# A change to a kernel

A Trainium2 kernel in raw Bass. Each change is traced through the code before it is run; then its result is given, and at the end why.

## The inputs

From the reference program:

~~~python
D_MODEL = 1024
BATCH = 1
SEQ = 256
DEPTH = 1
PLE_DIM = 256
MOBA_HEADS = 8
MOBA_HEAD_DIM = 64
MOBA_BLOCK = 256
MOBA_TOPK = 3
MOBA_Q_CHUNK = 32
ROPE_THETA = 500000.0
PARTIAL_ROT = MOBA_HEAD_DIM // 4
MOBA_W = MOBA_HEADS * MOBA_HEAD_DIM
MLA_HEADS = 8
MLA_Q_LORA = 512
MLA_KV_LORA = 256
MLA_NOPE = 64
MLA_ROPE = 32
MLA_V = 64
MLA_QK = MLA_NOPE + MLA_ROPE
MLA_ROPE_THETA = 10000.0
ATTN_Q_BLOCK = 128
PEER_HEADS = 8
PEER_N_KEYS = 128
PEER_N_EXPERTS = PEER_N_KEYS * PEER_N_KEYS
PEER_KEY_DIM = 256
PEER_TOPK = 16
PEER_TOKEN_CHUNK = 128
N_BRANCH = 2
IN_SPLITS = [MOBA_W, 2 * MOBA_W, 3 * MOBA_W, 3 * MOBA_W + MLA_Q_LORA,
             3 * MOBA_W + MLA_Q_LORA + MLA_KV_LORA,
             3 * MOBA_W + MLA_Q_LORA + MLA_KV_LORA + MLA_ROPE,
             3 * MOBA_W + MLA_Q_LORA + MLA_KV_LORA + MLA_ROPE + D_MODEL]
IN_COLS = 3 * MOBA_W + MLA_Q_LORA + MLA_KV_LORA + MLA_ROPE + N_BRANCH * D_MODEL
DEEPNORM_ALPHA = (2.0 * DEPTH) ** 0.25
NEG_INF = -1e30
def setup_inputs(seed: int = 0) -> dict:
    key = jax.random.key(seed)
    ks = jax.random.split(key, 24)
    f32 = jnp.float32
    L, D = DEPTH, D_MODEL
    def nrm(k, shape, scale):
        return jax.random.normal(k, shape, f32) * scale
    return {
        "x": nrm(ks[0], (BATCH, SEQ, D), 1.0),
        "p": nrm(ks[1], (DEPTH, BATCH, SEQ, PLE_DIM), 1.0),
        "w_in": nrm(ks[2], (L, D, IN_COLS), D ** -0.5),
        "b_gates": nrm(ks[3], (L, N_BRANCH, D), 0.02),
        "mla_q_norm": 1.0 + nrm(ks[4], (L, MLA_Q_LORA), 0.02),
        "w_q_up": nrm(ks[5], (L, MLA_Q_LORA, MLA_HEADS * MLA_QK), MLA_Q_LORA ** -0.5),
        "mla_kv_norm": 1.0 + nrm(ks[6], (L, MLA_KV_LORA), 0.02),
        "w_kv_up": nrm(ks[7], (L, MLA_KV_LORA, MLA_HEADS * (MLA_NOPE + MLA_V)), MLA_KV_LORA ** -0.5),
        "w_branch_moba": nrm(ks[8], (L, MOBA_W, D), MOBA_W ** -0.5),
        "w_branch_mla": nrm(ks[9], (L, MLA_HEADS * MLA_V, D), (MLA_HEADS * MLA_V) ** -0.5),
        "w_out": nrm(ks[10], (L, D, D), D ** -0.5 * DEEPNORM_BETA),
        "ln1_g": 1.0 + nrm(ks[11], (L, D), 0.02),
        "ln1_b": nrm(ks[12], (L, D), 0.02),
        "peer_w_q": nrm(ks[13], (L, D, PEER_HEADS * PEER_KEY_DIM), D ** -0.5),
        "peer_sub_keys": nrm(ks[14], (L, PEER_HEADS, 2, PEER_N_KEYS, PEER_KEY_DIM // 2), (PEER_KEY_DIM // 2) ** -0.5),
        "peer_u": nrm(ks[15], (L, PEER_N_EXPERTS, D), D ** -0.5),
        "peer_v": nrm(ks[16], (L, PEER_N_EXPERTS, D), DEEPNORM_BETA),
        "w_ple_proj": nrm(ks[17], (L, PLE_DIM, D), PLE_DIM ** -0.5 * DEEPNORM_BETA),
        "w_ple_gate": nrm(ks[18], (L, D, D), D ** -0.5),
        "b_ple_gate": nrm(ks[19], (L, D), 0.02),
        "ln2_g": 1.0 + nrm(ks[20], (L, D), 0.02),
        "ln2_b": nrm(ks[21], (L, D), 0.02),
    }
def setup_inputs(seed=0):
    import zlib
    import numpy as np
    out = dict(_drawn_inputs(seed))
    spreads = {}
    factors = {'b_gates': 8.0,
     'mla_q_norm': 7.383,
     'mla_kv_norm': 5.68,
     'b_ple_gate': 30.446,
     'ln2_g': 8.792,
     'ln2_b': 8.126}
    for name, (base, spread) in spreads.items():
        noise = np.random.default_rng([zlib.crc32(name.encode()), seed]).standard_normal(out[name].shape)
        drawn = base * np.exp(spread * noise) if base else spread * noise
        out[name] = __import__('jax').numpy.asarray(drawn.astype(out[name].dtype))
    for name, factor in factors.items():
        out[name] = (out[name] * factor).astype(out[name].dtype)
    return out
~~~

## The kernel

This version passes the check below. Parts that the changes do not touch are left out, as marked.

~~~python
from contextlib import ExitStack
import numpy as np
import concourse.bass as bass
from concourse import mybir
P = 128
D = 1024
T = 256
NT = T // P
KD = D // P
H = 8
DH = 64
ROT = DH // 4
# ... lines 13 to 19 left out
PH = 8
NK = 128
DKH = 128
HP = 2 * PH
TK = 16
SLOTS = PH * TK
PLE = 256
OHT = 8
# ... lines 28 to 30 left out
AHEAD = 20
# ... lines 32 to 41 left out
AX_X = mybir.AxisListType.X
C_ID, C_MASK, C_IOTA, C_ROPE = 0, P, P + T, 2 * P + T
# ... lines 44 to 47 left out
KB = 1024
class Banks:
    def __init__(self, ctx, nc, psum, order):
        self.psum = psum
        self.full = [ctx.enter_context(nc.semaphore(f"bank_full{b}")) for b in range(8)]
        self.drained = [ctx.enter_context(nc.semaphore(f"bank_drained{b}")) for b in range(8)]
        self.order = order
        self.at = {name: g for g, name in enumerate(order)}
    def fill(self, pe, name):
        g = self.at[name]
        if g >= 8:
            pe.wait_ge(self.drained[g % 8], g // 8)
        return self.psum[g % 8]
    def filled(self, name, last):
        last.then_inc(self.full[self.at[name] % 8], 1)
    def read(self, eng, name):
        g = self.at[name]
        eng.wait_ge(self.full[g % 8], g // 8 + 1)
        return self.psum[g % 8]
    def drain(self, name, last):
        last.then_inc(self.drained[self.at[name] % 8], 1)
    def await_drained(self, eng, name):
        g = self.at[name]
        eng.wait_ge(self.drained[g % 8], g // 8 + 1)
class Steps:
    def __init__(self, ctx, nc, name):
        self.sem = ctx.enter_context(nc.semaphore(name))
        self.n = 0
    def done(self, ins):
        ins.then_inc(self.sem, 1)
        self.n += 1
    def wait(self, eng):
        eng.wait_ge(self.sem, self.n)
def over(eng, lo, hi, step, unroll=4):
    rounds = (hi - lo) // unroll
    if rounds:
        with eng.Fori(0, rounds) as i:
            for r in range(unroll):
                step(i * unroll + (lo + r), lo + r)
    for b in range(lo + rounds * unroll, hi):
        step(b, b)
def group_order():
# ... lines 90 to 99 left out
    o += [("qmT", n, c) for n in range(NT) for c in range(2)]
    o += [("S", h) for h in range(SCORES_AHEAD)]
    for h in range(2 * H):
        o += [("PT", h)]
        if h + SCORES_AHEAD < 2 * H:
            o += [("S", h + SCORES_AHEAD)]
# ... lines 106 to 112 stand in the diff
            o += [("sim", n, hp // 4 - 1) for n in range(NT)]
    o += [("sim", n, 3) for n in range(NT)]
    o += [("slotT", w) for w in range(3)]
    return o
def memory(nc):
    m = {}
    base = -(-nc.sbuf_base // 32) * 32
    def put(name, shape, off, dt=F32):
        size = int(np.prod(shape[1:])) * (2 if dt == BF16 else 4)
        m[name] = nc.alloc_sbuf_tensor_at(name, shape, dt, offset=base + off)
        return off + -(-size // 32) * 32
# ... lines 124 to 142 left out
    assert o <= 196 * KB, o
# ... lines 144 to 147 left out
    put("xT", [P, KD, T], 180 * KB)
    m["qm"] = m["tok"]
    put("yT_hi", [P, 2, W // P, T], 0, F32R)
    put("yT_lo0", [P, W // P, T], 64 * KB, F32R)
    put("yT_lo1", [P, W // P, T], qk + 8 * KB, F32R)
    at = put("wb_hi", [P, 2, 2 * W // P, P], qk + 14 * KB, F32R)
    put("wb_lo", [P, 2, 2 * W // P, P], at, F32R)
    put("mergedT", [P, KD, T], qk)
    put("w_out", [P, KD, D], 16 * KB)
    put("x_tok", [P, NT, D], 48 * KB)
    put("ln1", [P, 2, D], 56 * KB)
    put("h", [P, NT, D], 196 * KB)
    o = put("consts", [P, C_COLS], 204 * KB)
    o = put("cols", [P, B_COLS], o)
# ... lines 162 to 175 stand in the diff
    o = put("cand2", [P, 2, TK * TK], o)
    o = put("eq", [P, 2, SLOTS // 4, TK], o)
    o = put("topv", [P, NT, HP, TK], o)
    o = put("topi", [P, NT, HP, TK], o, U32)
    o = put("topf", [P, NT, HP, TK], o)
    o = put("best", [P, NT, PH, TK], o)
    o = put("bpos", [P, NT, PH, TK], o, U32)
    o = put("bab", [P, 2, SLOTS // 4], o, U32)
    o = put("babf", [P, 2, SLOTS // 4], o)
    o = put("slot", [P, 3, NT, SLOTS], o)
    o = put("ex", [P, NT, PH, TK], o)
    o = put("pstat", [P, 2, NT, PH], o)
    assert o <= 176 * KB, o
    assert AHEAD <= 20
    o = put("gateT", [P, T], 148 * KB)
    o = put("keys", [P, 2, T], o, BF16)
    o = put("iota_t", [P, NK, OHT], o, BF16)
    assert o == 152 * KB, o
    o = put("oh1_plain", [P, 2, NK, OHT], o, BF16)
    o = put("oh1", [P, 2, OHT, NK], o)
    o = put("oh2", [P, 2, OHT, NK], o)
    assert o <= 176 * KB, o
    put("oh2_plain", [P, 2, NK, OHT], 192 * KB, BF16)
    o = put("u_raw", [P, 2, KD, P], 128 * KB)
# ... lines 200 to 224 left out
def rope(nc, dve, steps, src, dst, tmp, table, heads, rot, last):
    half = rot // 2
    cos = table[:, 0:rot].unsqueeze(1).to_broadcast([P, heads, rot])
    sin = table[:, rot:2 * rot].unsqueeze(1).to_broadcast([P, heads, rot])
    a, b = tmp
    steps.done(nc.vector.tensor_tensor(a, src, cos, ALU.mult))
    steps.done(nc.vector.tensor_tensor(b[:, :, 0:half], src[:, :, half:rot], sin[:, :, 0:half], ALU.mult))
    steps.done(nc.vector.tensor_tensor(b[:, :, half:rot], src[:, :, 0:half], sin[:, :, half:rot], ALU.mult))
    steps.wait(dve)
    last.done(nc.vector.tensor_tensor(dst, a, b, ALU.add))
    last.wait(dve)
def half_stats(nc, steps, st, z, c):
    steps.done(nc.vector.bn_stats(st[:, 6 * c:6 * c + 6], z[:, c * 512:(c + 1) * 512]))
def layer_norm(nc, dve, steps, st, z, out, gain, shift, var_ok, std_ok, n, last):
    steps.wait(dve)
    steps.done(nc.vector.bn_aggr(st[:, 12:14], st[:, 0:12]))
    steps.wait(dve)
    nc.vector.tensor_scalar(st[:, 14:15], st[:, 13:14], LN_EPS, None, ALU.add).then_inc(var_ok, 1)
    steps.done(nc.vector.scalar_tensor_tensor(out=z, in0=z, scalar=st[:, 12:13], in1=gain,
                                              op0=ALU.subtract, op1=ALU.mult))
    dve.wait_ge(std_ok, n + 1)
    steps.done(nc.vector.reciprocal(st[:, 16:17], st[:, 15:16]))
    steps.wait(dve)
    for c in range(2):
        half = slice(c * 512, (c + 1) * 512)
# ... lines 250 to 255 stand in the diff
W_WIDTHS = [CHUNK] * (KR0 // CHUNK - 1) + [CHUNK + ROPE] + [CHUNK] * (2 * D // CHUNK)
TOK_CHUNKS = KR0 // CHUNK
GPC = CHUNK // P
CQ_CHUNK = CQ0 // CHUNK
def front(nc, io, m, bank, block_in):
    ident = m["consts"][:, C_ID:C_ID + P]
    tok, small = m["tok"], m["small"]
    n_chunks = len(W_STARTS)
    scales = [DH ** -0.5] * H + [DQK ** -0.5] * H
    ss, rs = small[:, 0:4], small[:, 4:8]
    mx, nmx = small[:, 8:40], small[:, 40:72]
    den, rden = small[:, 72:104], small[:, 104:136]
    st = small[:, 136:160]
    with ExitStack() as ctx:
        def sem(name):
            return ctx.enter_context(nc.semaphore(name))
# ... lines 272 to 274 left out
        w_first_in = [sem(f"w_in_chunk0_half{i}_in") for i in range(2)]
        x_hi_ok, x_lo_ok = sem("x_hi_ready"), sem("x_lo_ready")
        w_first_hi_ok, w_first_ok = sem("w_in_first_hi"), sem("w_in_first_split")
        w_hi_ok, w_ok = sem("w_in_hi_ready"), sem("w_in_split")
        wq_in, wkv_in, wb_in = sem("w_q_up_in"), sem("w_kv_up_in"), sem("w_branch_in")
        wo_in, xt_in, ln_in = sem("w_out_in"), sem("x_rows_in"), sem("ln1_in")
# ... lines 281 to 286 stand in the diff
        qk_roped = Steps(ctx, nc, "qk_roped")
        lora_ready = Steps(ctx, nc, "lora_ready")
        qm_roped = Steps(ctx, nc, "qm_roped")
        nmax = Steps(ctx, nc, "neg_max_ready")
        probs_ok = Steps(ctx, nc, "probs_ready")
        merged_ok = Steps(ctx, nc, "merged_ready")
        h_ok = Steps(ctx, nc, "h_ready")
        block = ctx.enter_context(nc.Block())
        @block.sync
        def _(sp):
            xT = io["xT"].rearrange("(k p) t -> p k t", p=P)
            w_in = io["w_in"].rearrange("(k p) c -> p k c", p=P)
            for i, half in enumerate(HALVES):
                sp.dma_start(m["xT"][:, half], xT[:, half]).then_inc(x_in[i], 16)
                sp.dma_start(m["w_raw"][:, 0, half, 0:CHUNK], w_in[:, half, 0:CHUNK]).then_inc(w_first_in[i], 16)
# ... lines 302 to 326 left out
            for b in range(2):
                sp.dma_start(m["b_raw"][:, b], io["peer_wqT"][b]).then_inc(block_in[b], 16)
        @block.tensor
        def _(pe):
# ... lines 331 to 344 left out
            def turn(name, blocks, width=P):
                ps = bank.fill(pe, name)
                for i, b in enumerate(blocks):
                    last = nc.tensor.transpose(ps[0:width, i * P:(i + 1) * P], b, ident)
                bank.filled(name, last)
# ... lines 350 to 380 left out
            for n in range(NT):
                bank.await_drained(pe, ("cqT", n))
# ... lines 383 to 389 left out
            for n in range(NT):
                bank.await_drained(pe, ("ckvT", n))
# ... lines 392 to 419 left out
            def scores(h):
                if h == 0:
                    for n in range(NT):
                        bank.await_drained(pe, ("qT", n))
                        bank.await_drained(pe, ("kT", n))
                if h == H:
                    bank.await_drained(pe, ("krT",))
                    for g in range(H // 2):
                        bank.await_drained(pe, ("knT", g))
                    for n in range(NT):
                        bank.await_drained(pe, ("vm", n))
                        for c in range(2):
                            bank.await_drained(pe, ("qmT", n, c))
# ... lines 433 to 436 left out
            def values(h):
                bank.await_drained(pe, ("PT", h))
# ... lines 439 to 448 left out
            for h in range(2 * H):
                pe.wait_ge(probs_ok.sem, h + 1)
                pr = m["probs"][:, h % SLOTS_P]
                turn(("PT", h), [pr[:, 0, 0:P], pr[:, 1, 0:P], pr[:, 1, P:T]])
# ... lines 453 to 455 left out
            for h in range(2 * H):
                bank.await_drained(pe, ("Y", h))
            for c in range(KD):
                pe.wait_ge(wb_ok, c + 1)
                ps = bank.fill(pe, ("br", c))
# ... lines 461 to 465 left out
                bank.filled(("br", c), last)
            pe.wait_ge(merged_ok.sem, KD)
            pe.wait_ge(wo_in, 16)
            for n in range(NT):
                for c in range(2):
                    ps = bank.fill(pe, ("mix", n, c))
                    for k in range(KD):
                        last = nc.tensor.matmul(ps[:, :], m["mergedT"][:, k, n * P:(n + 1) * P],
# ... lines 474 to 479 stand in the diff
                bank.drain(name, nc.scalar.activation(dst, src(bank.read(act, name)), ACT.Copy))
            def w_hi(c):
                act.wait_ge(w_in_sem[c % 2], 16 * ((c + 1) // 2))
                if c >= 2:
                    used = c - 2
                    bank.read(act, ("tok", used, NT - 1) if used < TOK_CHUNKS
                              else ("gate", GPC * (used - TOK_CHUNKS) + GPC - 1))
                w = W_WIDTHS[c]
                nc.scalar.activation(m["wi_hi"][:, c % 2, :, 0:w], m["w_raw"][:, c % 2, :, 0:w],
                                     ACT.Copy).then_inc(w_hi_ok, 1)
            for i, half in enumerate(HALVES):
                act.wait_ge(x_in[i], 16)
                nc.scalar.activation(m["x_hi"][:, half], m["xT"][:, half], ACT.Copy).then_inc(x_hi_ok, 1)
                act.wait_ge(w_first_in[i], 16)
                nc.scalar.activation(m["wi_hi"][:, 0, half, 0:CHUNK], m["w_raw"][:, 0, half, 0:CHUNK], ACT.Copy).then_inc(w_first_hi_ok, 1)
# ... lines 495 to 501 left out
            for n in range(NT):
                for c in range(CQ_CHUNK, CQ_CHUNK + 3):
                    bank.await_drained(act, ("tok", c, n))
# ... lines 505 to 513 left out
            def gate(j):
                ps = bank.read(act, ("gate", j))
                bank.drain(("gate", j), nc.scalar.activation(m["sigT"][:, j // KD, j % KD, :], ps[:, 0:T], ACT.Sigmoid,
# ... lines 517 to 550 left out
            def y_hi(h):
                ps = bank.read(act, ("Y", h))
                r = slice(DH * (h % 2), DH * (h % 2) + DH)
                nc.scalar.activation(m["yT_hi"][r, h // H, h % H // 2, :], ps[0:DH, 0:T], ACT.Copy).then_inc(y_hi_ok, 1)
            def wb_hi(c):
                if c == 0:
                    act.wait_ge(wb_in, 32)
                    bank.read(act, ("S", 2 * H - 1))
                if c >= 2:
                    bank.read(act, ("br", c - 2))
                nc.scalar.activation(m["wb_hi"][:, c % 2].rearrange("p (b k) e -> p b k e", b=2),
                                     m["w_br"][:, :, :, c * P:(c + 1) * P], ACT.Copy).then_inc(wb_hi_ok, 1)
            expo(0)
            expo(1)
            for h in range(2 * H):
# ... lines 566 to 570 left out
                    y_hi(h - 2)
                if h >= HEADS_AHEAD:
                    bank.read(act, ("Y", h - HEADS_AHEAD))
                copy_out(("PT", h), m["probsT"][:, h % HEADS_AHEAD].rearrange("p a b -> p (a b)"), lambda ps: ps[:, 0:3 * P])
            y_hi(2 * H - 2)
            y_hi(2 * H - 1)
# ... lines 577 to 585 stand in the diff
            def table(n, rot):
                o = C_ROPE + n * ROPE_W + (0 if rot == ROT else 2 * ROT)
                return m["consts"][:, o:o + 2 * rot]
            def temps(heads, rot):
                return [x[:, 0:heads * rot].rearrange("p (h d) -> p h d", d=rot) for x in tmp]
            def w_lo(c):
                dve.wait_ge(w_hi_ok, c)
                w = W_WIDTHS[c]
                nc.vector.tensor_tensor(m["wi_lo"][:, c % 2, :, 0:w], m["w_raw"][:, c % 2, :, 0:w],
                                        m["wi_hi"][:, c % 2, :, 0:w].bitcast(F32), ALU.subtract).then_inc(w_ok, 1)
            for i, half in enumerate(HALVES):
                dve.wait_ge(x_hi_ok, i + 1)
                nc.vector.tensor_tensor(m["x_lo"][:, half], m["xT"][:, half], m["x_hi"][:, half].bitcast(F32),
                                        ALU.subtract).then_inc(x_lo_ok, 1)
                dve.wait_ge(w_first_hi_ok, i + 1)
                nc.vector.tensor_tensor(m["wi_lo"][:, 0, half, 0:CHUNK], m["w_raw"][:, 0, half, 0:CHUNK],
                                        m["wi_hi"][:, 0, half, 0:CHUNK].bitcast(F32), ALU.subtract).then_inc(w_first_ok, 1)
# ... lines 603 to 606 left out
            for n in range(NT):
                for c in range(V0 // CHUNK):
                    bank.await_drained(dve, ("tok", c, n))
# ... lines 610 to 616 left out
            dv.wait(dve)
            nc.vector.tensor_scalar(ss[:, NT:2 * NT], ss[:, NT:2 * NT], 1.0 / KVLORA, RMS_EPS,
                                    ALU.mult, ALU.add).then_inc(ms_ready, 1)
            dve.wait_ge(root_ready, 1)
            dv.done(nc.vector.reciprocal(rs, rs))
            dv.wait(dve)
            for n in range(NT):
# ... lines 624 to 626 left out
                bank.await_drained(dve, ("tok", TOK_CHUNKS - 1, n))
# ... lines 628 to 630 left out
            for which in ("qT", "kT"):
                for n in range(NT):
                    ps = bank.read(dve, (which, n))
                    bank.drain((which, n), nc.vector.tensor_copy(m[which][:, :, n * P:(n + 1) * P],
# ... lines 635 to 638 left out
            for which, K, col in (("cqT", QLORA // P, B_QN), ("ckvT", KVLORA // P, B_KVN)):
                for n in range(NT):
                    ps = bank.read(dve, (which, n))
                    gain = m["cols"][:, col:col + K].unsqueeze(2).to_broadcast([P, K, P])
                    bank.drain((which, n), nc.vector.tensor_tensor(
# ... lines 644 to 647 left out
            for n in range(NT):
                bank.await_drained(dve, ("qup", n, 0))
                bank.await_drained(dve, ("qup", n, 1))
                qr = m["qm"][:, n, 0:H * DQK].rearrange("p (h d) -> p h d", d=DQK)[:, :, DH:DQK]
                rope(nc, dve, dv, qr, qr, temps(H, ROPE), table(n, ROPE), H, ROPE, qm_roped)
            def mask_max(h):
# ... lines 654 to 663 left out
                bank.drain(("S", h), last)
                bank.await_drained(dve, ("S", h))
                nmax.done(nc.vector.tensor_scalar(nmx[:, 2 * h:2 * h + 2], mx[:, 2 * h:2 * h + 2], -1.0, None, ALU.mult))
            def normalise(h):
                dve.wait_ge(exped, h + 1)
                dv.done(nc.vector.reciprocal(rden[:, 2 * h:2 * h + 2], den[:, 2 * h:2 * h + 2]))
                dv.wait(dve)
# ... lines 671 to 674 left out
            def keep_y(h):
# ... lines 676 to 678 left out
                bank.drain(("Y", h), nc.vector.tensor_tensor(
                    m[f"yT_lo{h // H}"][r, h % H // 2, :], ps[0:DH, 0:T],
                    m["yT_hi"][r, h // H, h % H // 2, :].bitcast(F32), ALU.subtract))
            def wb_lo(c):
                dve.wait_ge(wb_hi_ok, c + 1)
                nc.vector.tensor_tensor(m["wb_lo"][:, c % 2].rearrange("p (b k) e -> p b k e", b=2),
                                        m["w_br"][:, :, :, c * P:(c + 1) * P],
                                        m["wb_hi"][:, c % 2].bitcast(F32).rearrange("p (b k) e -> p b k e", b=2),
                                        ALU.subtract).then_inc(wb_ok, 1)
# ... lines 688 to 699 left out
            for j in range(2 * KD):
                bank.await_drained(dve, ("gate", j))
            for c in range(KD):
                ps = bank.read(dve, ("br", c))
                t = m["probs"][:, c % 2]
                bank.drain(("br", c), nc.vector.tensor_tensor(t, ps[:, :].rearrange("p (b t) -> p b t", b=2),
                                                              m["sigT"][:, :, c, :], ALU.mult))
                if c + 2 < KD:
# ... lines 708 to 713 stand in the diff
                z = m["x_tok"][:, n, :]
                for c in range(2):
                    ps = bank.read(dve, ("mix", n, c))
                    zc = z[:, c * 512:(c + 1) * 512]
                    bank.drain(("mix", n, c), nc.vector.scalar_tensor_tensor(
                        out=zc, in0=zc, scalar=ALPHA, in1=ps[:, :], op0=ALU.mult, op1=ALU.add))
                    bank.await_drained(dve, ("mix", n, c))
# ... lines 721 to 726 stand in the diff
        nc.tensor.matmul(out, w_hi[:, k, :], x_lo[:, k, :], start=False, stop=False)
        last = nc.tensor.matmul(out, w_lo[:, k, :], x_hi[:, k, :], start=False, stop=(k == KD - 1))
    return last
def route(nc, io, m, bank, b_in, v_in):
    consts = m["consts"]
    ident, iota = consts[:, C_ID:C_ID + P], consts[:, C_IOTA:C_IOTA + NK]
    iota16 = consts[:, C_IOTA:C_IOTA + TK]
    GT = 4
    RINGS = 2
    RAW, RING = 2, 4
    BODY = RINGS * OHT
    BANKS = BODY // GT
# ... lines 739 to 751 stand in the diff
        g_free = sem("g_bank_free")
# ... lines 753 to 759 stand in the diff
            def load(src, base):
                def step(b, s):
                    sp.wait_ge(b_ok, b + base + 1)
                    sp.dma_start(m["b_raw"][:, s % RAW], src[bass.ds(b, 1)].rearrange("o p k e -> (o p) k e")
                                 ).then_inc(b_in[s % RAW], 16)
                return step
            over(sp, RAW, 4, load(io["peer_wqT"], 0))
            sp.dma_start(m["subk"][:], io["subkT"].rearrange("h d n -> d h n")).then_inc(subk_in, 16)
            over(sp, 4, HP, load(io["peer_wqT"], 0))
            over(sp, 0, AHEAD, load(io["uT"], HP))
            sp.wait_ge(oh1_ok, T // OHT + RINGS)
            sp.dma_start(m["v_raw"][:, 0], io["v"][0]).then_inc(v_in[0], 16)
        @block.gpsimd
        def _(pool):
            def split_lo(b, s):
                pool.wait_ge(b_hi_ok, b + 1)
# ... lines 776 to 794 stand in the diff
                    pe.wait_ge(subk_in, 16)
                for i in range(4):
                    bank.await_drained(pe, ("pq", 4 * c + i))
                for n in range(NT):
                    ps = bank.fill(pe, ("sim", n, c))
                    for i in range(4):
                        hp = 4 * c + i
                        last = nc.tensor.matmul(ps[:, i * NK:(i + 1) * NK], m["pqT"][:, hp, n * P:(n + 1) * P],
                                                m["subk"][:, hp, :], start=True, stop=True)
                    bank.filled(("sim", n, c), last)
            for hp in range(HP):
                bank.filled(("pq", hp), product(hp, hp, bank.fill(pe, ("pq", hp))[:, 0:T]))
# ... lines 807 to 810 left out
            for n in range(2):
                name = bank.order[spare[n] - 8]
                bank.await_drained(pe, name)
            def activations(b, s):
                pe.wait_ge(a_gelu, b + 1)
                product(b + HP, s, bank.psum[spare[s % 2] % 8][:, 0:T]).then_inc(b_done, 1)
# ... lines 817 to 823 stand in the diff
                bank.filled(("slotT", w), last)
            for w in range(3):
                bank.await_drained(pe, ("slotT", w))
            with pe.Fori(0, T // BODY) as i:
                for g in range(BANKS):
                    pe.wait_ge(g_free, i * BANKS + g + 1)
                    slot, t0 = g * GT // OHT, g * GT % OHT
                    if t0 == 0:
                        pe.wait_ge(oh1_ok, i * RINGS + RINGS + slot + 1)
                        pe.wait_ge(oh_ready, i * RINGS + RINGS + slot + 1)
                    for j in range(GT):
                        last = nc.tensor.matmul(bank.psum[g][:, j * NK:(j + 1) * NK], m["oh2"][:, slot, t0 + j, :],
                                                m["oh1"][:, slot, t0 + j, :], start=True, stop=True)
# ... lines 837 to 843 stand in the diff
                act.wait_ge(b_in[s % RAW], 16 * (b // 2 + 1) if isinstance(b, int) else b * 8 + (16 - 8 * (s % 2)))
                act.wait_ge(b_done, b + 1)
                nc.scalar.activation(m["b_hi"][:, s % RING], m["b_raw"][:, s % RAW], ACT.Copy).then_inc(b_hi_ok, 1)
            def keep_sims(c):
                for n in range(NT):
                    ps = bank.read(act, ("sim", n, c))
# ... lines 850 to 866 stand in the diff
                act.sem_inc(b_done, 1)
                bank.drain(("pq", hp), nc.scalar.activation(m["pqT"][:, hp, :], ps[:, 0:T], ACT.Copy))
                if hp % 4 == 0 and hp:
                    keep_sims(hp // 4 - 1)
            keep_sims(3)
            def gelu(b, s):
                act.wait_ge(b_done, b + HP + 1 + RING)
                nc.scalar.activation(m["ahead"][:, bass.ds(b, 1), :].rearrange("p o t -> p (o t)"),
                                     bank.psum[(len(bank.order) + s % 2) % 8][:, 0:T],
                                     ACT.Gelu).then_inc(a_gelu, 1)
# ... lines 877 to 882 stand in the diff
                bank.await_drained(act, ("slotT", w))
            act.sem_inc(g_free, BANKS)
            act.sem_inc(g_full, BANKS)
            act.sem_inc(oh1_ok, RINGS)
            act.sem_inc(oh_ready, RINGS)
            def widen(j, s):
                act.wait_ge(plain1_ok, j + 1)
                act.wait_ge(g_full, j * (OHT // GT) + OHT // GT)
                nc.scalar.activation(m["oh1"][:, s % RINGS], m["oh1_plain"][:, s % RINGS].rearrange("p k t -> p t k"),
                                     ACT.Copy).then_inc(oh1_ok, 1)
            def store(j, s):
                for g in range(OHT // GT):
                    act.wait_ge(g_full, j * (OHT // GT) + BANKS + g + 1)
                    nc.scalar.activation(m["G"][:, :, bass.ds(j * OHT + GT * g, GT)],
                                         bank.psum[(s % RINGS) * (OHT // GT) + g][:, :].rearrange("p (t i) -> p i t", t=GT),
                                         ACT.Copy).then_inc(g_free, 1)
            last = T // OHT - 1
            widen(0, 0)
            over(act, 0, last, lambda j, s: (widen(j + 1, s + 1), store(j, s)), unroll=RINGS)
            store(last, last)
        @block.vector
        def _(dve):
            def top16(rows):
                for src, _, vals, _ in rows:
                    dv.done(nc.vector.max(vals[:, 0:8], src))
                dv.wait(dve)
                for src, scratch, vals, idx in rows:
                    dv.done(nc.vector.max_index(idx[:, 0:8], vals[:, 0:8], src))
                    dv.done(nc.vector.match_replace(scratch, vals[:, 0:8], src, LOWEST))
                dv.wait(dve)
                for _, scratch, vals, _ in rows:
                    dv.done(nc.vector.max(vals[:, 8:16], scratch))
                dv.wait(dve)
# ... lines 916 to 925 stand in the diff
                    tv, ti, tf = (m[x][:, n, 4 * c:4 * c + 4, :] for x in ("topv", "topi", "topf"))
                    best, bpos = (m[x][:, n, 2 * c:2 * c + 2, :] for x in ("best", "bpos"))
                    top16([(m["sims"][:, n, 4 * c + i, :], m["sims2"][:, i, :], tv[:, i, :], ti[:, i, :])
                           for i in range(4)])
                    dv.done(nc.vector.tensor_copy(tf, ti))
                    tv4 = tv.rearrange("p (h e) k -> p h e k", e=2)
                    dv.done(nc.vector.tensor_tensor(
                        m["cand"][:].rearrange("p h (a b) -> p h a b", a=TK),
                        tv4[:, :, 0, :].unsqueeze(3).to_broadcast([P, 2, TK, TK]),
# ... lines 935 to 968 stand in the diff
            dv.wait(dve)
            slot_ok.done(nc.vector.tensor_tensor(m["slot"][:, 2].rearrange("p n (h k) -> p (n h) k", h=PH), ex,
                                                 inverse.unsqueeze(2).to_broadcast(heads), ALU.mult))
            for w, dst in enumerate((m["keys"][:, 0, :], m["keys"][:, 1, :], m["gateT"][:])):
                ps = bank.read(dve, ("slotT", w))
                bank.drain(("slotT", w), nc.vector.tensor_copy(dst, ps[:, 0:T]))
            for w in range(3):
                bank.await_drained(dve, ("slotT", w))
            rows = [P, NK, OHT]
            with dve.Fori(0, T // BODY) as i:
                for s in range(RINGS):
                    t = bass.ds(i * BODY + s * OHT, OHT)
                    dve.wait_ge(oh_ready, i * RINGS + s + 1)
                    nc.vector.tensor_tensor(m["oh2_plain"][:, s], m["iota_t"][:],
                                            m["keys"][:, 1, t].unsqueeze(1).to_broadcast(rows),
                                            ALU.is_equal).then_inc(plain2_ok, 1)
                    dve.wait_ge(oh1_ok, i * RINGS + s + 1)
                    nc.vector.tensor_tensor(m["oh1_plain"][:, s], m["iota_t"][:],
                                            m["keys"][:, 0, t].unsqueeze(1).to_broadcast(rows),
                                            ALU.is_equal).then_inc(plain1_ok, 1)
                    dve.wait_ge(plain2_ok, i * RINGS + s + 1)
                    dve.wait_ge(g_full, i * BANKS + (s + 1) * (OHT // GT))
                    nc.vector.tensor_tensor(m["oh2"][:, s], m["oh2_plain"][:, s].rearrange("p k t -> p t k"),
                                            m["gateT"][:, t].unsqueeze(2).to_broadcast([P, OHT, NK]),
                                            ALU.mult).then_inc(oh_ready, 1)
def experts(nc, io, m, bank, v_in):
# ... lines 995 to 998 left out
    RING = 2
    RAW_OVER = RING * KD * P // T
    HI_OVER = 2 * RAW_OVER
    with ExitStack() as ctx:
        def sem(name):
            return ctx.enter_context(nc.semaphore(name))
# ... lines 1005 to 1019 left out
        def _(sp):
# ... lines 1021 to 1024 left out
            def load_u(b, s):
                sp.wait_ge(u_ok, b - AHEAD + 1)
# ... lines 1027 to 1035 left out
            sp.sem_inc(gate_in, 16)
# ... lines 1037 to 1051 left out
        def _(pe):
            def activations(b, s):
                pe.wait_ge(u_ok, b - AHEAD + 1 + RING)
                pe.wait_ge(w_ok, b + 1)
                split_product(nc, acts[s % BANKS], m["u_hi"][:, s % RING], m["u_lo"][:, s % RING],
                              m["h_hi"], m["h_lo"]).then_inc(uh_done, 1)
# ... lines 1058 to 1075 left out
        def _(act):
            for free, depth in ((u_ok, RING), (v_ok, RING), (uh_done, RING), (wv_done, RING), (w_ok, BANKS)):
                act.sem_inc(free, depth)
            def u_hi(b, s):
                act.wait_ge(u_in[s % RING], loads(b - AHEAD, s))
                act.wait_ge(uh_done, b - AHEAD + 1)
                nc.scalar.activation(m["u_hi"][:, s % RING], m["u_raw"][:, s % RING], ACT.Copy).then_inc(u_hi_ok, 1)
            def gelu(b, s):
                act.wait_ge(uh_done, b - AHEAD + 1 + RING)
                nc.scalar.activation(acts[s % BANKS], acts[s % BANKS], ACT.Gelu).then_inc(gelu_ok, 1)
            def v_and_w_hi(b, s):
                act.wait_ge(v_in[s % RING], loads(b, s))
                act.wait_ge(wv_done, b + 1)
                nc.scalar.activation(m["v_hi"][:, s % RING], m["v_raw"][:, s % RING], ACT.Copy).then_inc(v_hi_ok, 1)
                act.wait_ge(prod_ok, b + 1)
                nc.scalar.activation(m["w_hi"][:, s % RING], prods[s % BANKS], ACT.Copy).then_inc(w_hi_ok, 1)
# ... lines 1092 to 1100 left out
            with act.Fori(0, KD) as i:
# ... lines 1102 to 1104 left out
                nc.scalar.activation(m["w_g_hi"][:, bass.ds(i, 1), :], m["w_g_raw"][:, bass.ds(i, 1), :],
                                     ACT.Copy).then_inc(gate_hi_ok, 1)
# ... lines 1107 to 1110 left out
        def _(dve):
            def u_lo(b, s):
                dve.wait_ge(u_hi_ok, b - AHEAD + 1)
                dve.wait_ge(uh_done, b - AHEAD + 1)
                nc.vector.tensor_tensor(m["u_lo"][:, s % RING], m["u_raw"][:, s % RING],
                                        m["u_hi"][:, s % RING].bitcast(F32), ALU.subtract).then_inc(u_ok, 1)
            def gated(b, s, a):
                nc.vector.tensor_tensor(prods[s % BANKS], a, m["G"][:, bass.ds(b, 1), :].rearrange("p o t -> p (o t)"),
                                        ALU.mult).then_inc(prod_ok, 1)
            def v_and_w_lo(b, s):
                v = s % RING
                dve.wait_ge(v_hi_ok, b + 1)
                nc.vector.tensor_tensor(m["v_lo"][:, v], m["v_raw"][:, v], m["v_hi"][:, v].bitcast(F32),
                                        ALU.subtract).then_inc(v_ok, 1)
                dve.wait_ge(w_hi_ok, b + 1)
                nc.vector.tensor_tensor(m["w_lo"][:, v], prods[s % BANKS], m["w_hi"][:, v].bitcast(F32),
                                        ALU.subtract).then_inc(w_ok, 1)
# ... lines 1128 to 1130 left out
            def step(b, s):
                dve.wait_ge(gelu_ok, b - AHEAD + 1)
# ... lines 1133 to 1139 left out
            dve.wait_ge(prod_ok, AHEAD)
# ... lines 1141 to 1152 left out
def tail(nc, io, m, bank):
    ident = m["consts"][:, C_ID:C_ID + P]
    st = m["small"][:, 136:160]
    psum = bank.psum
    with ExitStack() as ctx:
        def sem(name):
            return ctx.enter_context(nc.semaphore(name))
# ... lines 1160 to 1164 left out
        dv = Steps(ctx, nc, "tail_dve")
# ... lines 1166 to 1196 left out
        def _(act):
            for j, (n, c) in enumerate(pairs):
                act.wait_ge(rT_full, j + 1)
                nc.scalar.activation(m["rT_hi"][:, 4 * c:4 * c + 4, n * P:(n + 1) * P],
                                     psum[j][:, :].rearrange("p (k t) -> p k t", t=P), ACT.Copy).then_inc(rT_hi_ok, 1)
# ... lines 1202 to 1211 left out
        def _(dve):
# ... lines 1213 to 1216 left out
            for j, (n, c) in enumerate(pairs):
                dve.wait_ge(rT_hi_ok, j + 1)
                hi = m["rT_hi"][:, 4 * c:4 * c + 4, n * P:(n + 1) * P]
                nc.vector.tensor_tensor(m["rT_lo"][:, 4 * c:4 * c + 4, n * P:(n + 1) * P],
                                        psum[j][:, :].rearrange("p (k t) -> p k t", t=P), hi.bitcast(F32),
                                        ALU.subtract).then_inc(rT_lo_ok, 1)
            r_ok.wait(dve)
            for n in range(NT):
                for c in range(2):
# ... lines 1226 to 1233 left out
                    dv.wait(dve)
                    dv.done(nc.vector.tensor_tensor(z, z, m["r"][:, n, halves[c]], ALU.add))
                    dv.wait(dve)
# ... lines 1237 to 1245 left out
def program(nc, io):
    m = memory(nc)
    with ExitStack() as ctx:
        psum = [ctx.enter_context(nc.psum_tensor(f"bank{b}", [P, 512], F32)) for b in range(8)]
        bank = Banks(ctx, nc, psum, group_order())
        b_in = [ctx.enter_context(nc.semaphore(f"block_slot{k}")) for k in range(2)]
        v_in = [ctx.enter_context(nc.semaphore(f"v_slot{k}")) for k in range(2)]
# ... lines 1253 to 1310 left out
~~~

## The check

Each version is built for the chip and then run in the instruction-level simulator with its race detector on. The run must end, and the outputs must be finite and agree with the reference within bounds. A version can fail by a data race, a semaphore race, a deadlock, NaN or inf, wrong values, a read of memory that it has not written, or a refusal by the build. The simulator fills memory that was never written with NaN and refuses most reads of bytes that still belong to an earlier tile.

## Change 1, to the kernel above

~~~diff
--- before.py
+++ after.py
@@ -106,7 +106,7 @@
         o += [("Y", h)]
     o += [("br", c) for c in range(KD)]
     o += [("mix", n, c) for n in range(NT) for c in range(2)]
-    o += [("hT", n, c) for c in range(2) for n in range(NT)]
+    o += [("hT", n, c) for n in range(NT) for c in range(2)]
     for hp in range(HP):
         o += [("pq", hp)]
         if hp % 4 == 0 and hp:
@@ -162,14 +162,14 @@
     o = put("small", [P, 160], o)
     assert base + o <= nc.sbuf_usable_end, o
     put("G", [P, NK, T], 0)
-    o = put("hT", [P, KD, T], 0)
-    o = put("b_raw", [P, 2, KD, P], o)
-    o = put("b_hi", [P, 4, KD, P], o, F32R)
-    o = put("b_lo", [P, 4, KD, P], o, F32R)
+    o = put("b_raw", [P, 2, KD, P], 8 * KB)
     o = put("subk", [P, HP, NK], o)
     o = put("pqT", [P, HP, T], o)
     o = put("sims", [P, NT, HP, NK], o)
     o = put("sims2", [P, 4, NK], o)
+    assert o <= 64 * KB, o
+    o = put("b_hi", [P, 4, KD, P], 64 * KB, F32R)
+    o = put("b_lo", [P, 4, KD, P], o, F32R)
     assert o <= 128 * KB, o
     put("ahead", [P, AHEAD, T], 128 * KB)
     o = put("cand", [P, 2, TK * TK], 152 * KB)
@@ -250,6 +250,7 @@
         last.done(nc.vector.scalar_tensor_tensor(out=out[:, half], in0=z[:, half], scalar=st[:, 16:17],
                                                  in1=shift[:, half], op0=ALU.mult, op1=ALU.add))
     last.wait(dve)
+PAIRS = [(n, c) for n in range(NT) for c in range(2)]
 HALVES = (slice(0, KD // 2), slice(KD // 2, KD))
 QUP = ((0, 5 * DQK), (5 * DQK, H * DQK))
 W_STARTS = list(range(0, KR0, CHUNK)) + list(range(TOK, IN_COLS, CHUNK))
@@ -281,6 +282,7 @@
         ss_ready, root_ready, ms_ready = sem("squares_summed"), sem("root_ready"), sem("mean_square_ready")
         y_hi_ok = sem("y_hi_ready")
         wb_hi_ok, wb_ok = sem("w_branch_hi"), sem("w_branch_split")
+        b_first_hi_ok, h_hi_ok = sem("block_first_hi"), sem("h_hi_ready")
         exped = sem("exp_done")
         var_ok, std_ok = sem("var_ready"), sem("std_ready")
         dv = Steps(ctx, nc, "front_dve")
@@ -474,6 +476,10 @@
                                                 m["w_out"][:, k, c * 512:(c + 1) * 512],
                                                 start=(k == 0), stop=(k == KD - 1))
                     bank.filled(("mix", n, c), last)
+            for n in range(NT):
+                for c in range(2):
+                    pe.wait_ge(h_ok.sem, 2 * n + c + 1)
+                    turn(("hT", n, c), [m["h"][:, n, (4 * c + i) * P:(4 * c + i + 1) * P] for i in range(4)])
         @block.scalar
         def _(act):
             def copy_out(name, dst, src):
@@ -577,9 +583,17 @@
             for c in range(2, KD):
                 wb_hi(c)
             nc.scalar.activation(st[:, 17:18], ident[:, 0:1], ACT.Sqrt)
+            bank.read(act, ("br", KD - 1))
+            for b in range(2):
+                act.wait_ge(block_in[b], 16)
+                nc.scalar.activation(m["b_hi"][:, b], m["b_raw"][:, b], ACT.Copy).then_inc(b_first_hi_ok, 1)
             for n in range(NT):
                 act.wait_ge(var_ok, n + 1)
                 nc.scalar.activation(st[:, 15:16], st[:, 14:15], ACT.Sqrt).then_inc(std_ok, 1)
+            for j, (n, c) in enumerate(PAIRS):
+                ps = bank.read(act, ("hT", n, c))
+                nc.scalar.activation(m["h_hi"][:, 4 * c:4 * c + 4, n * P:(n + 1) * P],
+                                     ps[:, :].rearrange("p (k t) -> p k t", t=P), ACT.Copy).then_inc(h_hi_ok, 1)
         @block.vector
         def _(dve):
             tmp = [m["scratch"][:, QLORA + KVLORA + i * T:QLORA + KVLORA + (i + 1) * T] for i in range(2)]
@@ -708,6 +722,10 @@
                     wb_lo(c + 2)
                 bank.await_drained(dve, ("br", c))
                 merged_ok.done(nc.vector.tensor_tensor(m["mergedT"][:, c, :], t[:, 0, :], t[:, 1, :], ALU.add))
+            merged_ok.wait(dve)
+            for b in range(2):
+                dve.wait_ge(b_first_hi_ok, b + 1)
+                nc.vector.tensor_tensor(m["b_lo"][:, b], m["b_raw"][:, b], m["b_hi"][:, b].bitcast(F32), ALU.subtract)
             dve.wait_ge(xt_in, 16)
             dve.wait_ge(ln_in, 32)
             for n in range(NT):
@@ -721,6 +739,13 @@
                     half_stats(nc, dv, st, z, c)
                 layer_norm(nc, dve, dv, st, z, m["h"][:, n, :], m["ln1"][:, 0, :], m["ln1"][:, 1, :],
                            var_ok, std_ok, n, h_ok)
+            for j, (n, c) in enumerate(PAIRS):
+                dve.wait_ge(h_hi_ok, j + 1)
+                ps = bank.read(dve, ("hT", n, c))
+                t = slice(n * P, (n + 1) * P)
+                bank.drain(("hT", n, c), nc.vector.tensor_tensor(
+                    m["h_lo"][:, 4 * c:4 * c + 4, t], ps[:, :].rearrange("p (k t) -> p k t", t=P),
+                    m["h_hi"][:, 4 * c:4 * c + 4, t].bitcast(F32), ALU.subtract))
 def split_product(nc, out, w_hi, w_lo, x_hi, x_lo):
     for k in range(KD):
         nc.tensor.matmul(out, w_hi[:, k, :], x_hi[:, k, :], start=(k == 0), stop=False)
@@ -739,13 +764,12 @@
     with ExitStack() as ctx:
         def sem(name):
             return ctx.enter_context(nc.semaphore(name))
-        subk_in, split_ok = sem("sub_keys_in"), sem("h_split")
+        subk_in = sem("sub_keys_in")
         exp_ok = sem("gate_exp_ready")
         b_hi_ok = sem("block_hi_ready")
         b_ok = sem("block_split")
         b_done = sem("block_done")
         a_gelu = sem("ahead_gelu")
-        lo_ok = sem("h_lo_ready")
         oh1_ok = sem("onehot1_ready")
         oh_ready = sem("onehot_ready")
         g_full = sem("g_bank_full")
@@ -753,7 +777,8 @@
         dv = Steps(ctx, nc, "route_dve")
         plain1_ok, plain2_ok = sem("onehot1_plain"), sem("onehot2_plain")
         exp_in = Steps(ctx, nc, "gate_exp_in")
-        slot_ok = Steps(ctx, nc, "slots_ready")
+        slot_ok = Steps(ctx, nc, "gates_ready")
+        keys_ok = Steps(ctx, nc, "key_numbers_ready")
         block = ctx.enter_context(nc.Block())
         @block.sync
         def _(sp):
@@ -776,19 +801,12 @@
                 pool.wait_ge(b_done, b + 1)
                 nc.gpsimd.tensor_tensor(m["b_lo"][:, s % RING], m["b_raw"][:, s % RAW],
                                         m["b_hi"][:, s % RING].bitcast(F32), ALU.subtract).then_inc(b_ok, 1)
-            over(pool, 0, HP + AHEAD, split_lo)
+            over(pool, RAW, HP + AHEAD, split_lo)
         @block.tensor
         def _(pe):
-            for c in range(2):
-                for n in range(NT):
-                    ps = bank.fill(pe, ("hT", n, c))
-                    for i in range(4):
-                        k = 4 * c + i
-                        last = nc.tensor.transpose(ps[:, i * P:(i + 1) * P], m["h"][:, n, k * P:(k + 1) * P], ident)
-                    bank.filled(("hT", n, c), last)
-            pe.wait_ge(lo_ok, 2)
             def product(b, s, out):
-                pe.wait_ge(b_ok, b + 1 + RAW)
+                if not (isinstance(b, int) and b < RAW):
+                    pe.wait_ge(b_ok, b + 1 + RAW)
                 return split_product(nc, out, m["b_hi"][:, s % RING], m["b_lo"][:, s % RING], m["h_hi"], m["h_lo"])
             def similarities(c):
                 if c == 0:
@@ -817,7 +835,10 @@
             over(pe, 0, AHEAD, activations)
             pe.wait_ge(a_gelu, AHEAD + 2)
             for w in range(3):
-                pe.wait_ge(exp_in.sem if w < 2 else slot_ok.sem, 1)
+                if w < 2:
+                    pe.wait_ge(keys_ok.sem, 2)
+                else:
+                    pe.wait_ge(slot_ok.sem, 1)
                 ps = bank.fill(pe, ("slotT", w))
                 for n in range(NT):
                     last = nc.tensor.transpose(ps[:, n * P:(n + 1) * P], m["slot"][:, w, n, :], ident)
@@ -837,7 +858,8 @@
                     last.then_inc(g_full, 1)
         @block.scalar
         def _(act):
-            act.sem_inc(b_ok, RAW)
+            act.sem_inc(b_hi_ok, RAW)
+            act.sem_inc(b_ok, RAW + RAW)
             act.sem_inc(b_done, RING)
             act.sem_inc(a_gelu, 2)
             def split_hi(b, s):
@@ -850,17 +872,6 @@
                     bank.drain(("sim", n, c), nc.scalar.activation(
                         m["sims"][:, n, 4 * c:4 * c + 4, :], ps[:, :].rearrange("p (i k) -> p i k", k=NK), ACT.Copy))
             LEAD = 2
-            split_hi(0, 0)
-            for c in range(2):
-                for n in range(NT):
-                    ps = bank.read(act, ("hT", n, c))
-                    bank.drain(("hT", n, c), nc.scalar.activation(
-                        m["hT"][:, 4 * c:4 * c + 4, n * P:(n + 1) * P],
-                        ps[:, :].rearrange("p (k t) -> p k t", t=P), ACT.Copy))
-                for n in range(NT):
-                    bank.await_drained(act, ("hT", n, c))
-                nc.scalar.activation(m["h_hi"][:, HALVES[c]], m["hT"][:, HALVES[c]], ACT.Copy).then_inc(split_ok, 1)
-            split_hi(1, 1)
             for hp in range(HP):
                 split_hi(hp + LEAD, hp + LEAD)
                 ps = bank.read(act, ("pq", hp))
@@ -877,6 +888,7 @@
             over(act, 0, AHEAD - LEAD, lambda b, s: (split_hi(b + HP + LEAD, s + LEAD), gelu(b, s)))
             for b in range(AHEAD - LEAD, AHEAD):
                 gelu(b, b)
+            nc.scalar.activation(m["small"][:, 156:157], ident[:, 0:1], ACT.Exp)
             act.wait_ge(exp_in.sem, 1)
             nc.scalar.activation(m["ex"][:], m["ex"][:], ACT.Exp).then_inc(exp_ok, 1)
             for w in range(3):
@@ -916,10 +928,10 @@
                 for _, scratch, vals, idx in rows:
                     dv.done(nc.vector.max_index(idx[:, 8:16], vals[:, 8:16], scratch))
                 dv.wait(dve)
-            for c, half in enumerate(HALVES):
-                dve.wait_ge(split_ok, c + 1)
-                nc.vector.tensor_tensor(m["h_lo"][:, half], m["hT"][:, half], m["h_hi"][:, half].bitcast(F32),
-                                        ALU.subtract).then_inc(lo_ok, 1)
+            dv.done(nc.vector.tensor_copy(m["iota_t"][:], iota.unsqueeze(2).to_broadcast([P, NK, OHT])))
+            heads = [P, NT * PH, TK]
+            all_best, ex = (m[x][:].rearrange("p n h k -> p (n h) k") for x in ("best", "ex"))
+            total, inverse = (m["pstat"][:, j].rearrange("p n h -> p (n h)") for j in range(2))
             for c in range(4):
                 for n in range(NT):
                     bank.await_drained(dve, ("sim", n, c))
@@ -935,34 +947,8 @@
                         tv4[:, :, 1, :].unsqueeze(2).to_broadcast([P, 2, TK, TK]), ALU.add))
                     dv.wait(dve)
                     top16([(m["cand"][:, i, :], m["cand2"][:, i, :], best[:, i, :], bpos[:, i, :]) for i in range(2)])
-                    pos = bpos.rearrange("p h k -> p (h k)")
-                    dv.done(nc.vector.tensor_scalar(m["bab"][:, 0, :], pos, 4, None, ALU.logical_shift_right))
-                    dv.done(nc.vector.tensor_scalar(m["bab"][:, 1, :], pos, TK - 1, None, ALU.bitwise_and))
-                    dv.wait(dve)
-                    dv.done(nc.vector.tensor_copy(m["babf"][:], m["bab"][:]))
-                    dv.wait(dve)
-                    q = SLOTS // 4
-                    tf4 = tf.rearrange("p (h e) k -> p h e k", e=2)
-                    for e in range(2):
-                        dv.done(nc.vector.tensor_tensor(
-                            m["eq"][:, e], m["babf"][:, e, :].unsqueeze(2).to_broadcast([P, q, TK]),
-                            iota16.unsqueeze(1).to_broadcast([P, q, TK]), ALU.is_equal))
-                    dv.wait(dve)
-                    for e in range(2):
-                        eq4 = m["eq"][:, e].rearrange("p (h k) a -> p h k a", h=2)
-                        dv.done(nc.vector.tensor_tensor(
-                            eq4, eq4, tf4[:, :, e, :].unsqueeze(2).to_broadcast([P, 2, TK, TK]), ALU.mult))
-                    dv.wait(dve)
-                    for e in range(2):
-                        dv.done(nc.vector.tensor_reduce(m["slot"][:, e, n, c * q:(c + 1) * q], m["eq"][:, e],
-                                                        AX_X, ALU.add))
-            heads = [P, NT * PH, TK]
-            best, ex = (m[x][:].rearrange("p n h k -> p (n h) k") for x in ("best", "ex"))
-            total, inverse = (m["pstat"][:, j].rearrange("p n h -> p (n h)") for j in range(2))
-            dv.wait(dve)
-            exp_in.done(nc.vector.tensor_tensor(ex, best, best[:, :, 0:1].to_broadcast(heads), ALU.subtract))
-            dv.done(nc.vector.tensor_copy(m["iota_t"][:], iota.unsqueeze(2).to_broadcast([P, NK, OHT])))
-            dve.wait_ge(exp_ok, 1)
+                    final = c == 3 and n == NT - 1
+                    if final:                   dve.wait_ge(exp_ok, 1)
             dv.done(nc.vector.tensor_reduce(total, ex, AX_X, ALU.add))
             dv.wait(dve)
             dv.done(nc.vector.reciprocal(inverse, total))
~~~

### Trace

**Step 1. Hunks in order.**
- `group_order`: the `hT` groups go from c-major to n-major.
- `memory`: `hT` is dropped, `b_raw` stays at 8 KB, and `b_hi`/`b_lo` move to 64 KB.
- `PAIRS` is added: (0,0), (0,1), (1,0), (1,1).
- `front` semaphores: `b_first_hi_ok` and `h_hi_ok` are new.
- `front` PE: four `hT` transposes follow the `mix` groups.
- `front` ACT: `b_hi` slots 0 and 1 are split, then `h_hi` is written from PSUM.
- `front` DVE: `b_lo` slots 0 and 1, then `h_lo`, which drains the `hT` banks.
- `route` semaphores: `split_ok` and `lo_ok` go, `keys_ok` comes, and `slot_ok` is renamed on the chip.
- `route` Pool: `split_lo` starts at block `RAW`.
- `route` PE: the `hT` turn is removed, `product` skips its wait for b < 2, and slots 0 and 1 wait on `keys_ok`.
- `route` ACT: the initial increments grow, the first splits and the `hT` work are removed, and a dummy Exp is added.
- `route` DVE: the `h_lo` loop is removed, `iota_t` and aliases move up, and the position block after `top16` is replaced by `final` and a wait on `exp_ok`.

**Step 2. Do the `hT` groups still pair up?** PE issues n-outer, c-inner, waiting `h_ok.sem` at 2n+c+1: 1, 2, 3, 4. `layer_norm` calls `last.done` once per half, so pair (1,0) waits for 3, which is the first half of row tile 1. The transposes for (1,0) read columns 0 to 511, exactly that half. ACT and DVE walk `PAIRS` in the same order. Each group has one `filled` and one `drain`.

**Step 3. Could ACT and DVE collide in one `hT` bank?** DVE runs `dve.wait_ge(h_hi_ok, j + 1)` before its read, and that increment rides on ACT's own activation, so ACT has finished that bank. PE does not refill it until DVE's drain. The two engines may work at the same time on different banks, which the Trainium skill's PSUM page allows. Each DVE instruction has one PSUM input and one SBUF input, within that page's limit.

**Step 4. Do the new addresses hit live data in `front`?** `b_raw` is 2 × 8 × 128 × 4 = 8 KB at 8–16 KB, as before, since `hT` took 8 KB. `b_hi` is 16 KB at 64–80 KB and `b_lo` is 80–96 KB. `yT_lo0` sits at 64 KB, so a `b_hi` write before the last branch product would damage it. ACT first does `bank.read(act, ("br", KD - 1))`, which waits for that product's fill; matmuls finish in program order, so every reader of `yT_lo0` is done. `b_lo` waits for `b_first_hi_ok`, behind the same point. Other tensors at 68–96 KB are in lines left out, so no claim is made for them. In `route` the first group runs 8 + 8 (`b_raw`) + 8 (`subk`) + 16 (`pqT`) + 16 (`sims`) + 2 (`sims2`) = 58 KB, below 64.

**Step 5. Do the block counters agree in `route`?** ACT adds 2 to `b_hi_ok` and 4 to `b_ok`, in place of 0 and 2. Pool's first trip is b = 2: it waits `b_hi_ok >= 3`, so it needs one real split, that of block 2. `product(2)` waits `b_ok >= 5`, which is 4 plus that split. Blocks 0 and 1 skip the wait, because their halves were written in `front`. SP's load of block 2 waits `b_ok >= 3`, met by the initial 4, and the slot's readers belonged to `front`. ACT's `split_hi(2)` waits `b_done >= 3`, with 4 present. A middle trip, b = 6: Pool needs `b_hi_ok >= 7`, which is 2 plus blocks 2 to 6. At the end, `over(pool, 2, 36)` makes eight rounds of four, with s from 2 to 5, then b = 34 and 35. The phases mod 2 and mod 4 match b.

**Step 6. The dummy Exp and the early `iota_t`.** The Exp writes column 156 of `small`, which has 160 columns, from `ident`, a written constant. `iota_t` fills 150–152 KB, after `ahead` ends at 148 KB and before `cand` at 152 KB. Neither touches another printed `route` tensor.

**Step 7. Who raises `keys_ok`?** It is created as `Steps(ctx, nc, "key_numbers_ready")`. Its one use is `pe.wait_ge(keys_ok.sem, 2)` before `("slotT", 0)` and `("slotT", 1)`. The name is new, so any increment must appear on a plus line, and no plus line holds `keys_ok.done`. PE cannot get past w = 0.

**Step 8. Who raises `exp_in`?** The removed block held `exp_in.done(nc.vector.tensor_tensor(ex, best, best[:, :, 0:1].to_broadcast(heads), ALU.subtract))`. `all_best` and `ex` are now named near the top, as for a replacement subtraction, but `all_best` is never used afterwards. The replacement hunk header says 34 old lines become 8. Three context lines, the two plus lines and three more context lines make 8, so nothing in that hunk is hidden. Other `route` lines that stay hidden are unchanged ones; the printed old code shows a single `exp_in.done`, waited on at the value 1.

**Step 9. Follow the three queues.** DVE, for c = 0 to 3 and n = 0 and 1, runs `top16` over sims and candidates. At c = 3, n = 1, `final` is true and it issues `dve.wait_ge(exp_ok, 1)`. The only increment of `exp_ok` is on ACT's `nc.scalar.activation(m["ex"][:], m["ex"][:], ACT.Exp).then_inc(exp_ok, 1)`, behind `act.wait_ge(exp_in.sem, 1)`. With no producer of `exp_in`, ACT stops there, and DVE stops one line before the `total` reduction. Each queue is in order, so neither can reach a later instruction. PE finishes its `AHEAD` products, since ACT gives all 20 gelus before its stop and `a_gelu` reaches 22, and then stands on `keys_ok >= 2`. SP stands on `oh1_ok >= 34`.

**Step 10. What else is missing behind the stop?** The removed block also wrote `slot[:, 0]` and `slot[:, 1]`, the key numbers, and no line writes them now. `ex` is not written before ACT's Exp either. Both would be reads of unwritten bytes, but the waits of steps 7 and 8 stand in front of each: PE's transposes are behind `keys_ok`, and the Exp and the reduction are behind `exp_in` and `exp_ok`.

**Step 11. Weighing.** The moved buffers, block counters and `hT` pairing hold on the printed lines; what lies unseen at 68–96 KB in `front` is the only earlier place where a race could appear. The missing producers are certain on every schedule: `keys_ok` stays at 0 and `exp_in` gets no increment, so PE, ACT and DVE should all wait for ever in `route`. The unwritten `ex` and `slot` ought never to be read. The code keeps all the other new synchronisation and reads as an unfinished rewrite, not a timing stub. The forecast is a hang.

Verdict before the run: it deadlocks (chance of passing: 2 in 100).

### Result

The version deadlocked.

~~~text
DeadlockException: Deadlock detected!
simulate(): machine quiescent with 12 timeline(s) still parked — deadlock:
  The program has branches, so an instruction said to be still to come may never run.
  Core 0: PE is stuck at I-3233 (EventSemaphore, just before kernel.py:844): key_numbers_ready (Sem174) is 0 and must be >= 2. Nothing found on this core adds to it.
  Core 0: ACT is stuck at I-3517 (Activation, kernel.py:893): gate_exp_in (Sem172) is 0 and must be >= 1. Nothing found on this core adds to it.
  Core 0: DVE is stuck at I-3950 (TensorReduce, kernel.py:952): gate_exp_ready (Sem160) is 0 and must be >= 1. ACT I-3517 (Activation, kernel.py:893) would add 1, but ACT is stuck at it.
  Core 0: SP is stuck at I-2589 (DMACopy, kernel.py:796): onehot1_ready (Sem165) is 0 and must be >= 34. ACT I-3523 (EventSemaphore, just bef
~~~

## Trying a fix

Steps 7 and 8 found this: PE sees key_numbers_ready at 0, needing 2; ACT sees gate_exp_in at 0, needing 1. DVE's gate_exp_ready is ACT's consequence. SP's line is cut. A repair must supply both producers and step 10's key numbers, before DVE's final exp wait.

~~~diff
--- before.py
+++ after.py
@@ -949,5 +949,30 @@
                     top16([(m["cand"][:, i, :], m["cand2"][:, i, :], best[:, i, :], bpos[:, i, :]) for i in range(2)])
                     final = c == 3 and n == NT - 1
-                    if final:                   dve.wait_ge(exp_ok, 1)
+                    if final:
+                        exp_in.done(nc.vector.tensor_tensor(ex, all_best, all_best[:, :, 0:1].to_broadcast(heads),
+                                                            ALU.subtract))
+                    pos = bpos.rearrange("p h k -> p (h k)")
+                    dv.done(nc.vector.tensor_scalar(m["bab"][:, 0, :], pos, 4, None, ALU.logical_shift_right))
+                    dv.done(nc.vector.tensor_scalar(m["bab"][:, 1, :], pos, TK - 1, None, ALU.bitwise_and))
+                    dv.wait(dve)
+                    dv.done(nc.vector.tensor_copy(m["babf"][:], m["bab"][:]))
+                    dv.wait(dve)
+                    q = SLOTS // 4
+                    tf4 = tf.rearrange("p (h e) k -> p h e k", e=2)
+                    for e in range(2):
+                        dv.done(nc.vector.tensor_tensor(
+                            m["eq"][:, e], m["babf"][:, e, :].unsqueeze(2).to_broadcast([P, q, TK]),
+                            iota16.unsqueeze(1).to_broadcast([P, q, TK]), ALU.is_equal))
+                    dv.wait(dve)
+                    for e in range(2):
+                        eq4 = m["eq"][:, e].rearrange("p (h k) a -> p h k a", h=2)
+                        dv.done(nc.vector.tensor_tensor(
+                            eq4, eq4, tf4[:, :, e, :].unsqueeze(2).to_broadcast([P, 2, TK, TK]), ALU.mult))
+                    dv.wait(dve)
+                    for e in range(2):
+                        (keys_ok if final else dv).done(nc.vector.tensor_reduce(
+                            m["slot"][:, e, n, c * q:(c + 1) * q], m["eq"][:, e], AX_X, ALU.add))
+                    if final:
+                        dve.wait_ge(exp_ok, 1)
             dv.done(nc.vector.tensor_reduce(total, ex, AX_X, ALU.add))
             dv.wait(dve)
~~~

The last pair's two reductions raise keys_ok to 2, and earlier reductions are ordered before them by the dv waits. The subtraction raises exp_in once, after every best value is complete, so ACT can raise exp_ok. No buffer is added. The new risk is the final reductions reading eq while later one-hots reuse it, but the PE transposes and the slotT reads order these. Left-out lines and the later phases, hidden until now, remain a small risk. Chance of passing: 92 in 100.

The patched version passed the check.

The run confirms that the hang is gone and showed no second fault; the patched version was not run on a chip. The patch cures the fault and gives up no part of the change: ACT's Exp can still run beside the position work. The text before the patch asks for the key numbers "before DVE's final exp wait"; only `exp_in.done` must precede it, since the key reductions do not read `ex`. No printed line needs the same mend.

## Why change 1 failed

The deciding rule comes from the code and the message: a wait for at least a count passes only when instructions that can be reached raise its semaphore to that count. The change removed the only `exp_in.done` and added a wait on `keys_ok` with no `keys_ok.done`. Before the change, the subtraction's `exp_in.done` stood ahead of DVE's wait, and PE's first two groups of slot transposes waited on `exp_in`, so `keys_ok` was not needed. A chip would hang too; the Trainium skill's debugging page lists unsatisfiable semaphore waits among the causes of hangs. No chip run is shown.

The trace in hindsight. Steps 7 and 8 decided it and hold, and step 9 chained the stops as the message does. Step 1's "four `hT` transposes" are four groups of four transposes. Step 11 claims too much when it calls 68–96 KB "the only earlier place" for a race: `h_hi` and `h_lo` are now written in `front` too, and their addresses are in lines left out. The passing run settles for the simulator both doubts about `front`. The second fault in step 10, unwritten `ex` and `slot`, is gone in the patched version: the subtraction writes `ex` and the reductions write `slot`.

To carry over. When a change deletes instructions that raise a semaphore, or adds a wait, list each wait on the semaphores concerned, old and new, and find increments that can be reached and that add up to its value. A `Steps` object whose `sem` is waited on at a value above 0, with no `done` call or other increment, hangs the waiting engine.
